# Delta-rule sample path: the state product K·S is formed directly in token-major layout, with masked keys and early V transposes

A Trainium2 kernel in raw Bass, reviewed for correctness before it was run.

## The reference

~~~python
import math
import jax, jax.numpy as jnp
from jax import lax
import numpy as np
D_MODEL = 1024
BATCH = 1
SEQ = 512
DEPTH = 1
DEC_BATCH = 8
DEC_SEQ = 8
PAST_LEN = 4096
PAGE_SIZE = 128
N_MEM = 256
CONV_CH = 512
CONV_K = 31
DN_HEADS = 4
DN_DK = 128
DN_DV = 128
DN_QK = DN_HEADS * DN_DK
DN_V = DN_HEADS * DN_DV
QKV_W = 2 * DN_QK + DN_V
SHORT_K = 4
CHUNK = 64
X_HEADS = 4
X_HEAD_DIM = D_MODEL // X_HEADS
D_FF = 4 * D_MODEL
DEEPNORM_ALPHA = (2 * DEPTH) ** 0.25
DEEPNORM_BETA = (8 * DEPTH) ** -0.25
LN_EPS = 1e-5
RMS_EPS = 1e-6
L2_EPS = 1e-6
IN_SIZES = (2 * CONV_CH, QKV_W, DN_V, DN_HEADS, DN_HEADS, D_MODEL, D_MODEL)
IN_OFFSETS = tuple(sum(IN_SIZES[:i + 1]) for i in range(len(IN_SIZES) - 1))
N_IN = sum(IN_SIZES)
kernel_name = 'hybrid_conformer_gdn_decode_step'
def layer_norm(x, g, b):
    xf = x.astype(jnp.float32)
    mu = xf.mean(-1, keepdims=True)
    var = jnp.square(xf - mu).mean(-1, keepdims=True)
    return ((xf - mu) * lax.rsqrt(var + LN_EPS) * g.astype(jnp.float32) + b.astype(jnp.float32)).astype(x.dtype)
def l2_norm(x):
    xf = x.astype(jnp.float32)
    return xf * lax.rsqrt(jnp.sum(xf * xf, -1, keepdims=True) + L2_EPS)
def causal_dwconv(hist, x, w):
    xx = jnp.concatenate([hist.astype(x.dtype), x], axis=1)
    y = lax.conv_general_dilated(xx, w.astype(x.dtype)[:, None, :], (1,), 'VALID',
                                 dimension_numbers=('NWC', 'WIO', 'NWC'),
                                 feature_group_count=x.shape[-1])
    return y, xx[:, xx.shape[1] - (w.shape[0] - 1):]
def to_chunks(t, B, n, C, pad):
    t = t.astype(jnp.float32)
    t = jnp.pad(t, [(0, 0), (0, pad)] + [(0, 0)] * (t.ndim - 2))
    t = t.reshape((B, n, C) + t.shape[2:])
    t = jnp.swapaxes(t, 2, 3)
    return jnp.moveaxis(t, 1, 0)
def gated_delta_rule(q, k, v, beta, logdecay, s0):
    B, L, H, DK = q.shape
    C = min(CHUNK, L)
    n = -(-L // C)
    pad = n * C - L
    qc, kc, vc = (to_chunks(t, B, n, C, pad) for t in (q, k, v))
    bc, gc = (to_chunks(t, B, n, C, pad) for t in (beta, logdecay))
    G = jnp.cumsum(gc, axis=-1)
    idx = jnp.arange(C)
    tril = idx[:, None] >= idx[None, :]
    strict = idx[:, None] > idx[None, :]
    diff = G[..., :, None] - G[..., None, :]
    decay_mat = jnp.where(tril, jnp.exp(jnp.where(tril, diff, 0.0)), 0.0)
    kk = jnp.einsum('nbhid,nbhjd->nbhij', kc, kc)
    A = jnp.where(strict, bc[..., :, None] * kk * decay_mat, 0.0)
    M = A + jnp.eye(C, dtype=jnp.float32)
    eG = jnp.exp(G)
    rhs = jnp.concatenate([(bc * eG)[..., None] * kc, bc[..., None] * vc], axis=-1)
    sol = lax.linalg.triangular_solve(M, rhs, left_side=True, lower=True, unit_diagonal=True)
    Wc, Uv = sol[..., :DK], sol[..., DK:]
    Aqk = jnp.einsum('nbhid,nbhjd->nbhij', qc, kc) * decay_mat
    eGC = jnp.exp(G[..., -1])
    k_tail = kc * jnp.exp(G[..., -1:] - G)[..., None]
    def step(S, xs):
        w_, uv_, q_, aqk_, eg_, egc_, kt_ = xs
        U = uv_ - jnp.einsum('bhck,bhkv->bhcv', w_, S)
        o = eg_[..., None] * jnp.einsum('bhck,bhkv->bhcv', q_, S) + jnp.einsum('bhij,bhjv->bhiv', aqk_, U)
        S = egc_[..., None, None] * S + jnp.einsum('bhck,bhcv->bhkv', kt_, U)
        return S, o
    s_fin, o = lax.scan(step, s0.astype(jnp.float32), (Wc, Uv, qc, Aqk, eG, eGC, k_tail))
    o = jnp.swapaxes(jnp.moveaxis(o, 0, 1), 2, 3).reshape(B, n * C, H, -1)[:, :L]
    return o, s_fin
def hybrid_layer(x, mem_k, mem_v, conv_hist, qkv_hist, s0, p):
    B, L, _ = x.shape
    proj = x @ p['w_in']
    glu, qkv, og, beta_raw, dec_raw, g_a, g_b = jnp.split(proj, IN_OFFSETS, axis=-1)
    glu = glu + p['b_glu']
    u = glu[..., :CONV_CH] * jax.nn.sigmoid(glu[..., CONV_CH:])
    cv, conv_new = causal_dwconv(conv_hist, u, p['w_dw'])
    cv = jax.nn.silu(layer_norm(cv + p['b_dw'], p['ln_conv_g'], p['ln_conv_b']))
    br_a = cv @ p['w_conv_out']
    qkv, qkv_new = causal_dwconv(qkv_hist, qkv, p['w_short'])
    qkv = jax.nn.silu(qkv)
    q, k, v = jnp.split(qkv, (DN_QK, 2 * DN_QK), axis=-1)
    q = l2_norm(q.reshape(B, L, DN_HEADS, DN_DK)) * (DN_DK ** -0.5)
    k = l2_norm(k.reshape(B, L, DN_HEADS, DN_DK))
    v = v.reshape(B, L, DN_HEADS, DN_DV)
    beta = jax.nn.sigmoid(beta_raw.astype(jnp.float32))
    logdecay = -jnp.exp(p['a_log'].astype(jnp.float32)) * jax.nn.softplus(
        dec_raw.astype(jnp.float32) + p['dt_bias'].astype(jnp.float32))
    o, s_new = gated_delta_rule(q, k, v, beta, logdecay, s0)
    o = o * lax.rsqrt(jnp.mean(o * o, -1, keepdims=True) + RMS_EPS) * p['dn_norm_g'].astype(jnp.float32)
    o = o * jax.nn.silu(og.reshape(B, L, DN_HEADS, DN_DV).astype(jnp.float32))
    br_b = o.reshape(B, L, DN_V).astype(x.dtype) @ p['w_dn_out']
    mixed = jax.nn.sigmoid(g_a) * br_a + jax.nn.sigmoid(g_b) * br_b
    h = layer_norm(DEEPNORM_ALPHA * x + mixed @ p['w_o'], p['ln1_g'], p['ln1_b'])
    xq = (h @ p['w_xq']).reshape(B, L, X_HEADS, X_HEAD_DIM)
    sc = jnp.einsum('blhd,bmhd->bhlm', xq, mem_k.astype(xq.dtype)).astype(jnp.float32) * (X_HEAD_DIM ** -0.5)
    pr = jax.nn.softmax(sc, axis=-1).astype(h.dtype)
    xo = jnp.einsum('bhlm,bmhd->blhd', pr, mem_v.astype(h.dtype)).reshape(B, L, D_MODEL) @ p['w_xo']
    h = layer_norm(DEEPNORM_ALPHA * h + xo, p['ln2_g'], p['ln2_b'])
    ff = jnp.square(jax.nn.relu(h @ p['w_ff1'])) @ p['w_ff2']
    y = layer_norm(DEEPNORM_ALPHA * h + ff, p['ln3_g'], p['ln3_b'])
    return y, conv_new, qkv_new, s_new
def setup_inputs(seed: int = 0) -> dict:
    key = jax.random.key(seed)
    ks = iter(jax.random.split(key, 48))
    def nrm(shape, scale):
        return jax.random.normal(next(ks), shape, jnp.float32) * scale
    def gain(n):
        return 1.0 + nrm((DEPTH, n), 0.05)
    dt = jnp.exp(jax.random.uniform(next(ks), (DEPTH, DN_HEADS), jnp.float32,
                                    minval=math.log(1e-3), maxval=math.log(1e-1)))
    w_mem_kv = jnp.concatenate([nrm((DEPTH, D_MODEL, D_MODEL), D_MODEL ** -0.5),
                                nrm((DEPTH, D_MODEL, D_MODEL), D_MODEL ** -0.5 * DEEPNORM_BETA)], axis=-1)
    return {
        'x_prompt': nrm((BATCH, SEQ, D_MODEL), 1.0),
        'x_sample': nrm((DEC_BATCH, DEC_SEQ, D_MODEL), 1.0),
        'mem_prompt': nrm((BATCH, N_MEM, D_MODEL), 1.0),
        'state_conv': nrm((DEPTH, DEC_BATCH, CONV_K - 1, CONV_CH), 0.5),
        'state_qkv_conv': nrm((DEPTH, DEC_BATCH, SHORT_K - 1, QKV_W), 1.0),
        'state_delta': nrm((DEPTH, DEC_BATCH, DN_HEADS, DN_DK, DN_DV), DN_DK ** -0.5),
        'cache_mem_k': nrm((DEPTH, DEC_BATCH, N_MEM, X_HEADS, X_HEAD_DIM), 1.0),
        'cache_mem_v': nrm((DEPTH, DEC_BATCH, N_MEM, X_HEADS, X_HEAD_DIM), DEEPNORM_BETA),
        'w_in': nrm((DEPTH, D_MODEL, N_IN), D_MODEL ** -0.5),
        'b_glu': nrm((DEPTH, 2 * CONV_CH), 0.02),
        'w_dw': nrm((DEPTH, CONV_K, CONV_CH), CONV_K ** -0.5),
        'b_dw': nrm((DEPTH, CONV_CH), 0.02),
        'ln_conv_g': gain(CONV_CH),
        'ln_conv_b': nrm((DEPTH, CONV_CH), 0.02),
        'w_conv_out': nrm((DEPTH, CONV_CH, D_MODEL), CONV_CH ** -0.5 * DEEPNORM_BETA),
        'w_short': nrm((DEPTH, SHORT_K, QKV_W), SHORT_K ** -0.5),
        'a_log': jnp.log(jax.random.uniform(next(ks), (DEPTH, DN_HEADS), jnp.float32, minval=1.0, maxval=16.0)),
        'dt_bias': dt + jnp.log(-jnp.expm1(-dt)),
        'dn_norm_g': gain(DN_DV),
        'w_dn_out': nrm((DEPTH, DN_V, D_MODEL), DN_V ** -0.5 * DEEPNORM_BETA),
        'w_o': nrm((DEPTH, D_MODEL, D_MODEL), D_MODEL ** -0.5 * DEEPNORM_BETA),
        'ln1_g': gain(D_MODEL),
        'ln1_b': nrm((DEPTH, D_MODEL), 0.02),
        'w_xq': nrm((DEPTH, D_MODEL, D_MODEL), D_MODEL ** -0.5),
        'w_mem_kv': w_mem_kv,
        'w_xo': nrm((DEPTH, D_MODEL, D_MODEL), D_MODEL ** -0.5 * DEEPNORM_BETA),
        'ln2_g': gain(D_MODEL),
        'ln2_b': nrm((DEPTH, D_MODEL), 0.02),
        'w_ff1': nrm((DEPTH, D_MODEL, D_FF), D_MODEL ** -0.5 * DEEPNORM_BETA),
        'w_ff2': nrm((DEPTH, D_FF, D_MODEL), D_FF ** -0.5 * DEEPNORM_BETA),
        'ln3_g': gain(D_MODEL),
        'ln3_b': nrm((DEPTH, D_MODEL), 0.02),
    }
def reference(x_prompt, x_sample, mem_prompt, state_conv, state_qkv_conv, state_delta, cache_mem_k, cache_mem_v,
              w_in, b_glu, w_dw, b_dw, ln_conv_g, ln_conv_b, w_conv_out, w_short, a_log, dt_bias, dn_norm_g,
              w_dn_out, w_o, ln1_g, ln1_b, w_xq, w_mem_kv, w_xo, ln2_g, ln2_b, w_ff1, w_ff2, ln3_g, ln3_b):
    B = x_prompt.shape[0]
    h_p, h_s = x_prompt, x_sample
    p_conv, p_qkv, p_delta, p_mk, p_mv = [], [], [], [], []
    s_conv, s_qkv, s_delta = [], [], []
    for l in range(DEPTH):
        p = dict(w_in=w_in[l], b_glu=b_glu[l], w_dw=w_dw[l], b_dw=b_dw[l], ln_conv_g=ln_conv_g[l],
                 ln_conv_b=ln_conv_b[l], w_conv_out=w_conv_out[l], w_short=w_short[l], a_log=a_log[l],
                 dt_bias=dt_bias[l], dn_norm_g=dn_norm_g[l], w_dn_out=w_dn_out[l], w_o=w_o[l],
                 ln1_g=ln1_g[l], ln1_b=ln1_b[l], w_xq=w_xq[l], w_xo=w_xo[l], ln2_g=ln2_g[l], ln2_b=ln2_b[l],
                 w_ff1=w_ff1[l], w_ff2=w_ff2[l], ln3_g=ln3_g[l], ln3_b=ln3_b[l])
        mk, mv = jnp.split(mem_prompt @ w_mem_kv[l], 2, axis=-1)
        mk = mk.reshape(B, N_MEM, X_HEADS, X_HEAD_DIM)
        mv = mv.reshape(B, N_MEM, X_HEADS, X_HEAD_DIM)
        h_p, c_new, q_new, d_new = hybrid_layer(
            h_p, mk, mv,
            jnp.zeros((B, CONV_K - 1, CONV_CH), x_prompt.dtype),
            jnp.zeros((B, SHORT_K - 1, QKV_W), x_prompt.dtype),
            jnp.zeros((B, DN_HEADS, DN_DK, DN_DV), jnp.float32), p)
        p_conv.append(c_new)
        p_qkv.append(q_new)
        p_delta.append(d_new.astype(x_prompt.dtype))
        p_mk.append(mk)
        p_mv.append(mv)
        h_s, c2, q2, d2 = hybrid_layer(h_s, cache_mem_k[l], cache_mem_v[l], state_conv[l],
                                       state_qkv_conv[l], state_delta[l], p)
        s_conv.append(c2.astype(state_conv.dtype))
        s_qkv.append(q2.astype(state_qkv_conv.dtype))
        s_delta.append(d2.astype(state_delta.dtype))
    return (h_p, h_s, jnp.stack(p_conv), jnp.stack(p_qkv), jnp.stack(p_delta), jnp.stack(p_mk), jnp.stack(p_mv),
            jnp.stack(s_conv), jnp.stack(s_qkv), jnp.stack(s_delta))
_drawn_inputs = setup_inputs
def setup_inputs(seed=0):
    import zlib
    import numpy as np
    out = dict(_drawn_inputs(seed))
    spreads = {}
    factors = {'b_dw': 8.0,
     'ln_conv_g': 8.0,
     'ln_conv_b': 36.781,
     'dn_norm_g': 8.0,
     'ln1_b': 2.828,
     'ln2_b': 2.725,
     'ln3_b': 2.745}
    for name, (base, spread) in spreads.items():
        noise = np.random.default_rng([zlib.crc32(name.encode()), seed]).standard_normal(out[name].shape)
        drawn = base * np.exp(spread * noise) if base else spread * noise
        out[name] = __import__('jax').numpy.asarray(drawn.astype(out[name].dtype))
    for name, factor in factors.items():
        out[name] = (out[name] * factor).astype(out[name].dtype)
    return out
~~~

## The kernel before

This version passed the check below.

Parts that the change does not touch are left out, as marked.

~~~python
import numpy as np
import concourse.bass as bass
from concourse import mybir
from concourse.alu_op_type import AluOpType as ALU
D_MODEL, SEQ, DEC_BATCH, DEC_SEQ, N_MEM = 1024, 512, 8, 8, 256
CONV_CH, CONV_K, SHORT_K = 512, 31, 4
HEADS, DK = 4, 128
X_HEADS, X_DIM = 4, 256
D_FF = 4 * D_MODEL
ALPHA = 2.0 ** 0.25
LN_EPS, RMS_EPS, L2_EPS = 1e-5, 1e-6, 1e-6
P = 128
SAMPLE = DEC_BATCH * DEC_SEQ
TOK = SEQ + SAMPLE
HALF = TOK // 2
KB = D_MODEL // P
RING, RAW = 4, 2
CT = CONV_CH // P
QT = 3 * HEADS
TILES = SEQ // P
CH, QH = CONV_K - 1, SHORT_K - 1
UP, US = CH + SEQ, CH + DEC_SEQ
RP, RS = QH + SEQ, QH + DEC_SEQ
QUARTERS = D_FF // D_MODEL
C_QKV, C_GLU, C_OG, C_GA, C_MIX, C_WO, C_MEM, C_XQ, C_XO, C_FF = 0, 12, 20, 24, 32, 48, 56, 72, 80, 88
CHUNKS = 152
O_QKV, O_GLU, O_OG, O_GA, O_GB, O_WO, O_MEM, O_XQ, O_XO, O_FF = 0, 12, 20, 24, 32, 40, 48, 64, 72, 80
FILL = C_MIX - C_GLU
SLICES = 4
GROUPS, GT = DEC_BATCH // 4, 4 * DEC_SEQ
WIDTHS = [("b_glu", 8), ("b_dw", 4), ("cg", 4), ("cb", 4), ("dng", 1), ("g1", 8), ("b1", 8), ("g2", 8), ("b2", 8),
          ("g3", 8), ("b3", 8), ("w_dw", CT * CONV_K), ("w_short", QT * SHORT_K), ("a_log", 4), ("dt_bias", 4)]
PAR = {n: sum(w for _, w in WIDTHS[:i]) for i, (n, _) in enumerate(WIDTHS)}
NPAR = sum(w for _, w in WIDTHS)
LEVELS = [1, 2, 4, 8, 16, 32, 64]
def build(nc, A):
    f32, f32r = mybir.dt.float32, mybir.dt.float32r
    ACT = mybir.ActivationFunctionType
    X = mybir.AxisListType.X
    mul, add, sub = ALU.mult, ALU.add, ALU.subtract
    BASE, KIB = 16512, 1024
    R0, R1, R2, R3 = 48, 84, 120, 156
    def at(name, kib, shape, dtype=f32):
        return nc.alloc_sbuf_tensor_at(name, shape, dtype, offset=BASE + int(kib * KIB))
    def pair(name, kib, n=KB, w=TOK):
# ... lines 46 to 53 left out
    x = pair("x", R0)
    kv = at("kv", R0, [P, 4, 2 * X_HEADS * N_MEM])
    h2 = pair("h2", R0)
    shift = at("shift", R0, [P, KB, TOK])
    xraw = at("xraw", R1 + 18, [P, KB, TOK])
    u = at("u", R1, [P, CT, UP + DEC_BATCH * US])
    sga = at("sga", R1 + 18, [P, KB, TOK])
    memraw = at("memraw", R1, [P, KB, N_MEM])
    mem = pair("mem", R1 + 8, KB, N_MEM)
    ao = pair("ao", R1)
    qraw = at("qraw", R2, [P, QT, RP + DEC_BATCH * RS])
    qhist = at("qhist", R2 + 28.5, [P, QT, DEC_BATCH * QH])
    qlast = at("qlast", R2 + 30, [P, QT, (1 + DEC_BATCH) * QH])
    dl = at("dl", R2, [P, 2, 8, SEQ])
    sst = [at(f"sst{h}", R2 + (h + 1) % HEADS * 4, [P, DEC_BATCH, DK]) for h in range(HEADS)]
    sw = at("sw", R2 + 16, [P, 8, HEADS, SAMPLE])
    sktm = at("sktm", R2 + 20, [P, DEC_BATCH, DK])
    skt = at("skt", R2 + 24, [P, HEADS, DK])
    sz = at("sz", R2 + 26, [P, HEADS, DK])
    sld = at("sld", R2 + 26, [P, HEADS, DK])
    su = at("su", R2 + 28, [P, HEADS, DK])
    szt = at("szt", R2 + 30, [P, HEADS, SAMPLE])
    tmp = at("tmp", R2, [P, 2, TOK])
    nrm = at("nrm", R2 + 4.5, [P, 2, TOK])
    cv_sq = at("cv_sq", R2 + 9, [P, CT, TOK])
    lmask = at("lmask", R2 + 32, [P, len(LEVELS), P])
    mixed = pair("mixed", R2)
    h1 = pair("h1", R2)
    hid = pair("hid", R2)
    qkv = at("qkv", R3, [P, QT, TOK])
    z = (at("z_hi", R1, [P, KB, TOK], f32r), at("z_lo", R3, [P, KB, TOK], f32r))
    gb = at("gb", R3 + 18, [P, 2, TOK])
    mx = at("mx", R3 + 22.5, [P, 2, 2, TOK])
    res = at("res", R3, [P, KB, TOK])
    aq = at("aq", R3, [P, KB, TOK])
    mk = at("mk", R3 + 18, [P, KB, N_MEM])
    mv = at("mv", R3 + 26, [P, 2, D_MODEL])
    ht = at("ht", R3 + 18, [P, 2, TOK])
    hs = at("hs", R3 + 22.5, [P, 2, TOK])
    sgate = at("sgate", R3 + 27, [P, HEADS, TOK])
    cv = at("cv", R3 + 36, [P, CT, TOK])
    l2s, l2r = cv[:, 2:4], sgate[:, 0:2]
    bdr = at("bdr", R3 + 36, [8, TOK])
# ... lines 97 to 119 left out
    ps = [nc.alloc_psum_tensor(f"bank{i}", [P, 512], f32) for i in range(8)]
    HALVES = (slice(0, HALF), slice(HALF, TOK))
    PT, ST, SL = slice(0, SEQ), slice(SEQ, TOK), slice(0, SAMPLE)
# ... lines 123 to 130 left out
    rms_sq = (sig[:, 0], sig[:, 1], tmp[:, 0], tmp[:, 1])
    def tiled(a, n=P):
        return a.rearrange("p (c i) -> p c i", i=n)
    def u_s(j):
        return u[:, j, UP:].rearrange("p (b t) -> p b t", t=US)
    K_, V_, NB_, QK_, X_, Y_, P_, W_ = range(8)
    S_NB, S_QK, S_X, S_Y, S_P, S_W, S_D, S_E = range(8)
# ... lines 138 to 140 left out
    def S(name):
        if name not in sems:
            sems[name] = nc.alloc_semaphore(name)
# ... lines 144 to 148 left out
    N_STORES = 1 + 1 + 2 * CT + 2 + KB
    CONSTS = 13
# ... lines 151 to 159 left out
    WHOLE = ((slice(0, TOK), (0, 1), 0, 2),)
    BY_HALF = ((HALVES[0], (0,), 0, 1), (HALVES[1], (1,), 1, 1))
    def ln_step(name, what, steps, part, k):
        return ln(name, what, 2 * steps, part[2] * steps + k * part[3])
    class Chain:
        def __init__(self, eng, name, start=0):
            self.eng, self.sem, self.n, self.start = eng, S(name), 0, start
        def step(self, ins):
            self.n += 1
            ins.then_inc(self.sem, 1)
        def wait(self, back=0):
            if self.n > back:
                self.eng.wait_ge(self.sem, self.start + self.n - back)
        def __call__(self, ins):
            self.step(ins)
            self.wait()
    block_ctx = nc.Block()
    block = block_ctx.__enter__()
    @block.sync
    def _(sp):
# ... lines 180 to 207 left out
        for h in range(HEADS):
            sp.dma_start(sst[h][:], A["sdelta"][:, h]).then_inc(S("sst_loaded"), 16)
        weights(C_GLU + 8, C_WO + 4)
        sp.wait_ge(gemm_done, C_WO)
# ... lines 212 to 229 left out
    def _(pool):
# ... lines 231 to 247 left out
        lo_parts(0, C_GLU + 8)
        pool.wait_ge(S("s_scaled"), 2)
        pool.wait_ge(S("s_yz"), 1)
        for h in range(HEADS):
            if h:
                pool.wait_ge(S("s_ds"), h)
            nc.gpsimd.tensor_tensor(sktm[SL], rep(skt[SL, h], DEC_BATCH), bc(same8[SL], DK), mul).then_inc(S("s_ktm"), 1)
        lo_parts(C_GLU + 8, C_FF + RING)
        for part in BY_HALF:
# ... lines 257 to 266 left out
    def _(pe):
        SPANS = ((0, HALF), (HALF, TOK))
# ... lines 269 to 340 left out
        T = nc.tensor
# ... lines 342 to 364 left out
        nc.tensor.matmul(ps[7][SL, 80:84], lhsT=triu8[SL], rhs=ld[SL, TILES], start=True, stop=True)\
            .then_inc(S("g_done"), 1)
        between(4)
        pe.wait_ge(S("l2_inv"), 1)
        pe.wait_ge(S("gcol_ready"), 1)
        for i in range(2 * HEADS):
            if i >= 2:
                pe.wait_ge(S("l2_done"), i - 1)
            spread((ps[6], ps[7]) if i % 2 == 0 else (ps[4], ps[5]), i, l2r[:, 0]).then_inc(S("l2_bc"), 1)
        pe.wait_ge(S("sld_ready"), 1)
        for h in range(HEADS):
            ins = T.matmul(ps[4][:, h * SAMPLE:(h + 1) * SAMPLE], lhsT=sld[SL, h], rhs=triu8[SL], start=True, stop=True)
        ins.then_inc(S("s_products"), 1)
        for h in range(HEADS):
            k, q = qkv[:, HEADS + h, ST], qkv[:, h, ST]
            T.matmul(ps[5][SL, h * SAMPLE:(h + 1) * SAMPLE], lhsT=k, rhs=k, start=True, stop=True)
            ins = T.matmul(ps[5][SL, (4 + h) * SAMPLE:(5 + h) * SAMPLE], lhsT=k, rhs=q, start=True, stop=True)
        ins.then_inc(S("s_products"), 1)
        for h in range(HEADS):
            ins = T.transpose(ps[6][SL, h * DK:(h + 1) * DK], qkv[:, HEADS + h, ST], ident)
        ins.then_inc(S("s_products"), 1)
        between(4)
        def sw_all(bank, a, b, width=SAMPLE, off=0):
            for h in range(HEADS):
                ins = T.matmul(bank[SL, off + h * width:off + (h + 1) * width], lhsT=a(h), rhs=b(h), start=True,
                               stop=True)
            return ins
        for n in range(3):
            pe.wait_ge(S("s_as"), n + 1)
            if n > 0:
                pe.wait_ge(S("s_xy"), 2 * n)
            sw_all(ps[4], lambda h: sw[SL, S_W, h], lambda h: sw[SL, S_X, h] if n else ident[SL, SL])\
                .then_inc(S("s_ax"), 1)
            between()
            if n > 0:
                pe.wait_ge(S("s_p"), n)
                sw_all(ps[5], lambda h: sw[SL, S_Y, h], lambda h: sw[SL, S_P, h])
                sw_all(ps[5], lambda h: sw[SL, S_P, h], lambda h: sw[SL, S_Y, h], off=256).then_inc(S("s_xax"), 1)
                between()
        pe.wait_ge(S("sst_loaded"), 16 * HEADS)
        pe.wait_ge(S("s_scaled"), 2)
        for h in range(HEADS):
            for b in range(DEC_BATCH):
                ins = T.matmul(ps[6][:, h * SAMPLE + 8 * b:h * SAMPLE + 8 * b + 8], lhsT=sst[h][:, b],
                               rhs=qkv[:, HEADS + h, SEQ + 8 * b:SEQ + 8 * b + 8], start=True, stop=True)
        ins.then_inc(S("s_ks"), 1)
        between()
        pe.wait_ge(S("s_zt"), 1)
        for h in range(HEADS):
            ins = T.transpose(ps[7][SL, h * DK:(h + 1) * DK], szt[:, h], ident)
        ins.then_inc(S("s_ztt"), 1)
        between()
        pe.wait_ge(S("s_z"), 1)
        pe.wait_ge(S("s_xy"), 6)
        sw_all(ps[4], lambda h: sw[SL, S_Y, h], lambda h: sz[SL, h], width=DK).then_inc(S("s_yz"), 1)
        between()
        pe.wait_ge(S("s_u"), 1)
        for h in range(HEADS):
            T.matmul(ps[5][:, h * SAMPLE:(h + 1) * SAMPLE], lhsT=su[SL, h], rhs=sw[SL, S_QK, h], start=True, stop=False,
                     skip_group_check=True)
            for b in range(DEC_BATCH):
                ins = T.matmul(ps[5][:, h * SAMPLE + 8 * b:h * SAMPLE + 8 * b + 8], lhsT=sst[h][:, b],
                               rhs=qkv[:, h, SEQ + 8 * b:SEQ + 8 * b + 8], start=False, stop=(b == DEC_BATCH - 1),
                               skip_group_check=True)
        ins.then_inc(S("s_o"), 1)
        between()
        for h in range(HEADS):
            pe.wait_ge(S("s_ktm"), h + 1)
            if h > 0:
                pe.wait_ge(S("s_new"), 3 * h)
            else:
                pe.wait_ge(S("s_z"), 1)
            for b in range(DEC_BATCH):
                ins = T.matmul(ps[6 + b // 4][:, (b % 4) * DK:(b % 4 + 1) * DK], lhsT=sktm[SL, b],
                               rhs=su[SL, h], start=True, stop=True)
            ins.then_inc(S("s_ds"), 1)
            between()
        pe.wait_ge(S("s_new"), 3 * HEADS)
        pe.wait_ge(S("s_otaken"), 1)
        for pr in range(2):
            HH = range(2)
            q = [tiled(qkv[:, 2 * pr + hh, PT]) for hh in HH]
            k = [tiled(qkv[:, HEADS + 2 * pr + hh, PT]) for hh in HH]
            v = [tiled(qkv[:, 2 * HEADS + 2 * pr + hh, PT]) for hh in HH]
            b0, b1 = (ps[4], ps[6]), (ps[5], ps[7])
            def four(bank, a, b, tr=False):
                for c in range(TILES):
                    o = bank[:, c * P:(c + 1) * P]
                    ins = T.transpose(o, a(c), ident) if tr else T.matmul(o, lhsT=a(c), rhs=b(c), start=True, stop=True)
                return ins
            for hh in HH:
                pe.wait_ge(S("ldb"), at_head(pr, hh))
                if pr:
# ... lines 458 to 672 left out
    def _(act):
        A_ = nc.scalar.activation
        def split(c, turns=0):
            act.wait_ge(raw_loaded[c % RAW], turns * 16 + 16 * (c // RAW + 1))
            A_(whi[:, c % RING], raw[:, c % RAW], ACT.Copy).then_inc(hi_ready, 1)
        def store(dst, src):
            act.dma_start(dst, src).then_inc(stored, 16)
        split(0)
        for kb in range(KB):
            if kb % 2 == 0:
                act.wait_ge(S(f"x_loaded{kb // 2}"), 16)
            A_(x[0][:, kb], xraw[:, kb], ACT.Copy).then_inc(S("in_hi"), 1)
        for c in range(1, RING):
            split(c)
        act.wait_ge(S("par_loaded"), 48)
        A_(bdw[0][:], wbd[:], ACT.Copy).then_inc(S("bdw_split"), 1)
        act.wait_ge(S("q_pad"), 2)
        with act.Fori(0, QT // RING) as g:
            for s in range(RING):
# ... lines 692 to 696 left out
                A_(qraw[:, bass.ds(j, 1), RP:].rearrange("p o (b t) -> p (o b) t", t=RS)[:, :, QH:],
                   tiled(hi[:, SEQ - HALF:HALF], DEC_SEQ), ACT.Copy).then_inc(taken[s % 2], 1)
                split(RING + s, 2 * g)
                act.wait_ge(S("q_conv"), g * (8 * RING) + 8 * (s + 1))
# ... lines 701 to 737 left out
        for h, half in enumerate(HALVES):
            A_(bdr[:, half], ps[4 + h][0:8, 0:HALF], ACT.Copy).then_inc(S("bd_rows"), 1)
        act.wait_ge(S("consts"), CONSTS)
        act.wait_ge(S("q_silu"), 2 * HEADS)
        ch = Chain(act, "act_own")
        for i in range(2 * HEADS):
            if i >= 2:
                act.wait_ge(S("l2_sum"), i - 1)
            A_(l2s[:, i % 2], qkv[:, i], ACT.Square).then_inc(S("l2_sq"), 1)
            if i == 3:
                act.wait_ge(S("dve_own"), 5)
                ch(A_(sp1, sp1, ACT.Exp))
                A_(nega, par[:, PAR["a_log"]:PAR["a_log"] + 4], ACT.Exp).then_inc(S("exp_ready"), 1)
            if i == 5:
                act.wait_ge(S("sp_plus1"), 1)
                A_(sp1, sp1, ACT.Ln).then_inc(S("ln_ready"), 1)
        act.wait_ge(S("l2_sum"), 2 * HEADS)
        for h, half in enumerate(HALVES):
            A_(l2r[0:8, 0, half], ps[4 + h][0:8, 0:HALF], ACT.Sqrt, bias=eps_l2[0:8]).then_inc(S("l2_root"), 1)
        A_(beta, bd[:, :, 0:4], ACT.Sigmoid).then_inc(S("beta_ready"), 1)
        between(SLICES + 2)
        act.wait_ge(S("qraw_free"), 1)
        store(A["qlast"][:], qlast[:])
        between(2)
        act.wait_ge(S("s_gd"), 4)
        ch = Chain(act, "act_own", 1)
        ch.step(A_(sw[:, S_E], ps[4][:, 0:4 * SAMPLE], ACT.Exp))
        ch.step(A_(sw[SL, S_D], sw[SL, S_D], ACT.Exp))
        between(4)
        between()
        for n in range(1, 3):
            act.wait_ge(S("s_ax"), n + 1)
            A_(sw[SL, S_P], ps[4][SL, 0:4 * SAMPLE], ACT.Copy).then_inc(S("s_p"), 1)
            between(2)
        between()
        act.wait_ge(S("s_ztt"), 1)
        A_(sz[SL], ps[7][SL, :], ACT.Copy).then_inc(S("s_z"), 1)
        between(2)
        act.wait_ge(S("s_o"), 1)
        A_(qkv[:, 2 * HEADS:, ST], tiled(ps[5][:, 0:4 * SAMPLE], SAMPLE), ACT.Copy).then_inc(S("s_otaken"), 1)
        between()
        for h in range(HEADS):
            act.wait_ge(S("s_new"), 3 * (h + 1))
            act.dma_start(A["sdelta_out"][:, h], sst[h][:])\
                .then_inc(S("states_out" if h < HEADS - 1 else "last_state_out"), 16)
            between()
        for pr in range(2):
            b0 = (ps[4], ps[6])
            for hh in range(2):
                act.wait_ge(S("gd"), TILES * at_head(pr, hh))
                A_(dl[:, hh, P_], b0[hh][:, :], ACT.Exp).then_inc(S("egrow"), 1)
                A_(dl[:, hh, W_], dl[:, hh, W_], ACT.Exp).then_inc(S("decay"), 1)
            between(3)
            act.wait_ge(S("last_state_out"), 16)
            for hh in range(2):
                act.wait_ge(S("vt"), at_head(pr, hh))
                A_(dl[:, hh, V_], b0[hh][:, :], ACT.Copy).then_inc(S("vt_taken"), 1)
            between(2)
            for n in range(1, len(LEVELS)):
                for hh in range(2):
                    act.wait_ge(S("ax"), at_level(pr, n, hh))
                    A_(dl[:, hh, P_], b0[hh][:, :], ACT.Copy).then_inc(S("p_ready"), 1)
                between(2)
            for c in range(TILES):
# ... lines 802 to 812 left out
        for h in range(HEADS):
            A_(rms_sq[h], qkv[:, 2 * HEADS + h], ACT.Square).then_inc(S("norm_sq"), 1)
        act.wait_ge(S("s_new_p"), at_tile(1, TILES - 1, 1))
        store(A["pdelta_out"][:], pst[:])
# ... lines 817 to 830 left out
        for h in range(HEADS):
            act.wait_ge(S("rms_out"), h + 1)
            A_(z[0][:, CT + h], qkv[:, 2 * HEADS + h], ACT.Copy).then_inc(S("z_hi"), 1)
        for j in range(CT):
            act.wait_ge(S("cv_silu"), j + 1)
            A_(z[0][:, j], cv[:, j], ACT.Copy).then_inc(S("z_hi"), 1)
            if j < 2:
                cv_sigmoid(j + 2)
# ... lines 839 to 846 left out
        def mixed_hi(c, m, again=0):
# ... lines 848 to 850 left out
            act.wait_ge(S("mixed"), mm + 1)
            A_(mixed[0][:, bass.ds(mm, 1)], mx[:, m % 2, 0:1], ACT.Copy).then_inc(S("mixed_hi"), 1)
        act.wait_ge(S("z_lo"), KB)
        gate_b(C_MIX, 0)
# ... lines 855 to 890 left out
        for kb in range(KB):
            A_(mem[0][:, kb], memraw[:, kb], ACT.Copy).then_inc(S("in_hi"), 1)
        squares("ln1", C_WO, 1, 2)
        for i in range(KB):
# ... lines 895 to 897 left out
            act.wait_ge(gemm_done, c + 1)
            A_(mk[:, i], out_pair(i)[0][:, 0:N_MEM], ACT.Copy).then_inc(taken[i % 2], 1)
            split(c + RING)
            if i > 4:
                ln_affine("ln1", "g1", "b1", i - 5, h1)
        for i in range(0, KB, 2):
            c = C_MEM + KB + i
            act.wait_ge(gemm_done, c + 2)
            for mb in range(2):
                A_(mv[:, mb, i * P:(i + 2) * P], out_pair(mb)[0][:, 0:2 * P], ACT.Copy).then_inc(taken[mb], 1)
            split(c + RING)
            split(c + RING + 1)
# ... lines 910 to 932 left out
        def flipped(h):
# ... lines 934 to 936 left out
            for mb in range(2):
                A_(apt[:, mb], ps[4 + mb][:, :], ACT.Copy).then_inc(S("att_pt"), 1)
        def out_hi(h):
            act.wait_ge(S("att_o"), h + 1)
            for d in range(2):
                A_(ao[0][:, 2 * h + d, PT], ps[6 + d][:, :], ACT.Copy).then_inc(S("ao_hi"), 1)
        def sample_exps(g):
            act.wait_ge(S("s_max"), 3 * (g + 1))
# ... lines 945 to 1010 left out
    def _(dve):
        V = nc.vector
        for kb in range(KB):
            dve.wait_ge(S("in_hi"), kb + 1)
            V.tensor_tensor(x[1][:, kb], xraw[:, kb], x[0][:, kb].bitcast(f32), sub).then_inc(S("in_lo"), 1)
        dve.wait_ge(S("bdw_split"), 1)
        V.tensor_tensor(bdw[1][:], wbd[:], bdw[0][:].bitcast(f32), sub).then_inc(S("bdw_split"), 1)
        dve.wait_ge(S("in_lo"), KB)
        dve.wait_ge(S("par_loaded"), 48)
# ... lines 1020 to 1022 left out
        def conv_taps(ch, weight, src_p, src_s, dst_p, dst_s, taps, bias=None):
            for k in taps:
                for src, dst in ((src_p, dst_p), (src_s, dst_s)):
                    ch.wait(1)
                    w = weight(k)
                    if k == 0:
# ... lines 1029 to 1032 left out
        with dve.Fori(0, QT // RING) as g:
            for s in range(RING):
# ... lines 1035 to 1040 left out
                conv_taps(ch, lambda k: par[:, bass.ds(wcol + k, 1)],
# ... lines 1042 to 1044 left out
                          out[:, :, ST].rearrange("p o (b t) -> p (o b) t", t=DEC_SEQ), range(SHORT_K))
                ch.wait()
                dve.wait_ge(S("q_sig"), g * RING + s + 1)
                o = out.rearrange("p o t -> p (o t)")
                V.tensor_tensor(o, o, sig[:, s % 2], mul).then_inc(S("q_silu"), 1)
        V.tensor_copy(qlast[:, :, 0:QH], qraw[:, :, SEQ:RP])
        V.tensor_copy(qlast[:, :, QH:].rearrange("p j (b t) -> p j b t", t=QH),
                      qraw[:, :, RP:].rearrange("p j (b t) -> p j b t", t=RS)[:, :, :, DEC_SEQ:]).then_inc(S("qraw_free"), 1)
        dve.wait_ge(S("consts"), CONSTS)
        dve.wait_ge(S("cst_loaded"), 16 * (2 + CT))
# ... lines 1055 to 1064 left out
        def filler():
            for f in range(FILL):
# ... lines 1067 to 1069 left out
                if c < C_OG and f % 2:
# ... lines 1071 to 1078 left out
                    V.scalar_tensor_tensor(u_s(i)[:, :, CH:], tiled(hi[:, SEQ - HALF:HALF], DEC_SEQ), bias,
                                           tiled(sig[:, i % 2, ST], DEC_SEQ), add, mul).then_inc(taken[1], 1)
                    dve.wait_ge(taken[1], O_GLU // 2 + i + 1)
                    written[0] += 1
# ... lines 1083 to 1094 left out
        own = ch = Chain(dve, "dve_own")
        dve.wait_ge(S("par_loaded"), 48)
        ch(V.memset(bd, 0.0))
        dve.wait_ge(S("bd_flip"), 1)
        V.tensor_copy(bd[:, 0:TILES], ps[6][:, 0:32].rearrange("p (t c) -> p t c", c=8))
        ch(V.tensor_copy(bd[SL, TILES], ps[6][SL, 32:40]))
        ch(V.tensor_tensor(sp0, bd[:, :, 4:8], rep(par[:, PAR["dt_bias"]:PAR["dt_bias"] + 4], 5), add))
        ch(V.tensor_scalar(sp1, sp0, -1.0, None, mul))
        ch(V.tensor_tensor(sp1, sp0, sp1, ALU.min))
        ch = own
        dve.wait_ge(S("exp_ready"), 1)
        V.tensor_scalar(sp1, sp1, 1.0, None, add).then_inc(S("sp_plus1"), 1)
        ch(V.tensor_scalar(nega, nega, -1.0, None, mul))
        ch(V.tensor_scalar(sp0, sp0, 0.0, None, ALU.max))
        dve.wait_ge(S("ln_ready"), 1)
        ch(V.tensor_tensor(sp0, sp0, sp1, add))
        V.tensor_tensor(ld, sp0, rep(nega, 5), mul).then_inc(S("ld_ready"), 1)
        dve.wait_ge(S("g_done"), 1)
        V.tensor_copy(gcol[SL, TILES], ps[7][SL, 80:84])
        V.tensor_copy(gcol[:, 0:TILES], ps[7][:, 64:80].rearrange("p (t c) -> p t c", c=4))\
            .then_inc(S("gcol_ready"), 1)
        dve.wait_ge(S("l2_root"), 2)
        V.reciprocal(l2r[0:8, 0], l2r[0:8, 0]).then_inc(S("l2_inv"), 1)
        between(SLICES + 2)
        for i in range(2 * HEADS):
            dve.wait_ge(S("l2_bc"), i + 1)
            for h, half in enumerate(HALVES):
                ins = V.scalar_tensor_tensor(qkv[:, i, half], ps[6 - 2 * (i % 2) + h][:, 0:HALF],
                                             DK ** -0.5 if i < HEADS else 1.0, qkv[:, i, half], mul, mul)
            ins.then_inc(S("l2_done"), 1)
        dve.wait_ge(S("gcol_ready"), 1)
        dve.wait_ge(S("ld_ready"), 1)
        dve.wait_ge(S("l2_done"), 2 * HEADS)
        dve.wait_ge(stored, 16)
        dve.wait_ge(S("beta_ready"), 1)
        V.tensor_copy(sld[SL], bc(ld[SL, TILES], DK)).then_inc(S("sld_ready"), 1)
        V.memset(pst[:], 0.0).then_inc(S("pst_zero"), 1)
        dve.wait_ge(S("s_products"), 1)
        for h in range(HEADS):
            V.tensor_scalar(sw[SL, S_D, h], ps[4][SL, h * SAMPLE:(h + 1) * SAMPLE], gcol[SL, TILES, h:h + 1], 0.0,
                            sub, ALU.min).then_inc(S("s_gd"), 1)
        between(2, 1)
        dve.wait_ge(S("act_own"), 3)
        D, E = sw[SL, S_D], sw[:, S_E]
        ch(V.tensor_tensor(D, D, rep(triu8[SL], HEADS), mul))
        ch.step(V.tensor_reduce(stail[SL], D.rearrange("p h (b t) -> p h b t", t=DEC_SEQ)[:, :, :, DEC_SEQ - 1], X, add))
        ch.step(V.tensor_copy(seglast, E.rearrange("p h (b t) -> p h b t", t=DEC_SEQ)[:, :, :, DEC_SEQ - 1]))
        dve.wait_ge(S("s_products"), 2)
        ch(V.tensor_tensor(sw[SL, S_NB], tiled(ps[5][SL, 0:256], SAMPLE), D, mul))
        ch(V.tensor_tensor(sw[SL, S_NB], sw[SL, S_NB], bc(beta[SL, TILES], SAMPLE), mul))
        ch.step(V.tensor_tensor(sw[SL, S_QK], tiled(ps[5][SL, 256:512], SAMPLE), D, mul))
        dve.wait_ge(S("s_products"), 3)
        ch(V.tensor_tensor(skt[SL], tiled(ps[6][SL, :]), bc(stail[SL], DK), mul))
        V.tensor_tensor(qkv[:, 0:HEADS, ST], qkv[:, 0:HEADS, ST], E, mul).then_inc(S("s_scaled"), 1)
        V.tensor_tensor(qkv[:, HEADS:2 * HEADS, ST], qkv[:, HEADS:2 * HEADS, ST], E, mul).then_inc(S("s_scaled"), 1)
        between(4)
        for n in range(3):
            if n:
                dve.wait_ge(S("s_ax"), n)
                dve.wait_ge(S("s_xy"), 2 * n)
            V.tensor_tensor(sw[SL, S_W], sw[SL, S_NB], rep(lmask[SL, n, SL], HEADS), mul).then_inc(S("s_as"), 1)
            if n:
                between()
            if n == 0:
                dve.wait_ge(S("s_as"), 1)
                dve.wait_ge(S("s_ax"), 1)
                V.tensor_tensor(sw[SL, S_X], rep(ident[SL, SL], HEADS), tiled(ps[4][SL, 0:256], SAMPLE), sub)\
                    .then_inc(S("s_xy"), 1)
                V.tensor_tensor(sw[SL, S_Y], rep(ident[SL, SL], HEADS), sw[SL, S_W], sub).then_inc(S("s_xy"), 1)
            else:
                dve.wait_ge(S("s_xax"), n)
                for i, k in enumerate((S_X, S_Y)):
                    V.tensor_tensor(sw[SL, k], sw[SL, k], tiled(ps[5][SL, 256 * i:256 * (i + 1)], SAMPLE), sub)\
                        .then_inc(S("s_xy"), 1)
                dve.wait_ge(S("s_xy"), 2 * (n + 1))
            between()
        dve.wait_ge(S("s_ks"), 1)
        V.tensor_tensor(szt[:], qkv[:, 2 * HEADS:, ST], tiled(ps[6][:, 0:256], SAMPLE), sub).then_inc(S("s_zt"), 1)
        between(2)
        dve.wait_ge(S("s_yz"), 1)
        V.tensor_tensor(su[SL], tiled(ps[4][SL, :]), bc(beta[SL, TILES], DK), mul).then_inc(S("s_u"), 1)
        between(2)
        ch.wait()
        for h in range(HEADS):
            if h == 0:
                dve.wait_ge(S("s_o"), 1)
            V.tensor_tensor(sst[h][:], sst[h][:], bc(seglast[:, h], DK), mul).then_inc(S("s_new"), 1)
            dve.wait_ge(S("s_new"), 3 * h + 1)
            dve.wait_ge(S("s_ds"), h + 1)
            for i in range(2):
                half = sst[h][:, 4 * i:4 * i + 4]
                V.tensor_tensor(half, half, tiled(ps[6 + i][:, :]), add).then_inc(S("s_new"), 1)
            between(1, 1)
        dve.wait_ge(S("s_otaken"), 1)
        dve.wait_ge(S("s_new"), 3 * HEADS)
        dve.wait_ge(S("states_out"), 16 * (HEADS - 1))
        for pr in range(2):
            b0, b1 = (ps[4], ps[6]), (ps[5], ps[7])
            for hh in range(2):
# ... lines 1194 to 1204 left out
            for hh in range(2):
                h = 2 * pr + hh
                dve.wait_ge(S("decay"), at_head(pr, hh))
                D, E = dt(hh, W_), dt(hh, P_)
# ... lines 1209 to 1211 left out
                dve.wait_ge(S("kk"), at_head(pr, hh))
                V.tensor_tensor(dt(hh, NB_), tiled(b1[hh][:, :]), D, mul).then_inc(S("nb_raw"), 1)
                dve.wait_ge(S("nb_raw"), at_head(pr, hh))
                ch.step(V.tensor_tensor(dt(hh, NB_), dt(hh, NB_), bc(beta[:, 0:TILES, h], P), mul))
                dve.wait_ge(S("qk"), at_head(pr, hh))
                V.tensor_tensor(dt(hh, QK_), tiled(b0[hh][:, :]), D, mul).then_inc(S("qk_taken"), 1)
            def blocks_of(n):
                for hh in range(2):
# ... lines 1220 to 1223 left out
                    V.tensor_tensor(dt(hh, W_), dt(hh, NB_), rep(lmask[:, n], TILES), mul).then_inc(S("as_ready"), 1)
            ch.wait()
            blocks_of(0)
            for hh in range(2):
                dve.wait_ge(S("as_ready"), at_level(pr, 0, hh))
                V.tensor_tensor(dt(hh, Y_), rep(ident, TILES), dt(hh, W_), sub).then_inc(S("y_first"), 1)
            for hh in range(2):
                h = 2 * pr + hh
                dve.wait_ge(S("kt"), at_head(pr, hh))
                dve.wait_ge(S("last_state_out"), 16)
                ch.wait()
                ch.step(V.tensor_tensor(dt(hh, K_), tiled(b1[hh][:, :]), bc(etail[:, hh], P), mul))
                for w in (HEADS + h, h):
                    V.tensor_tensor(qkv[:, w, PT], qkv[:, w, PT], dl[:, hh, P_], mul).then_inc(S("scaled"), 1)
            for hh in range(2):
                dve.wait_ge(S("y_first"), at_head(pr, hh))
                dve.wait_ge(S("ax"), at_level(pr, 0, hh))
                V.tensor_tensor(dt(hh, X_), rep(ident, TILES), tiled(b0[hh][:, :]), sub).then_inc(S("xy"), 2)
            dve.wait_ge(S("xy"), 2 * at_level(pr, 0, 1))
            blocks_of(1)
            between(4, 3)
            for n in range(1, len(LEVELS)):
                between()
                for hh in range(2):
                    dve.wait_ge(S("xy"), 2 * at_level(pr, n - 1, hh))
                    if n < len(LEVELS) - 1:
                        dve.wait_ge(S("xax"), (pr * 5 + n - 1) * 2 + hh + 1)
                        V.tensor_tensor(dt(hh, X_), dt(hh, X_), tiled(b1[hh][:, :]), sub).then_inc(S("xy"), 1)
                        dve.wait_ge(S("yay"), (pr * 6 + n - 1) * 2 + hh + 1)
                        V.tensor_tensor(dt(hh, Y_), dt(hh, Y_), tiled(b0[hh][:, :]), sub).then_inc(S("xy"), 1)
                    else:
                        dve.wait_ge(S("yay"), (pr * 6 + n - 1) * 2 + hh + 1)
                        V.tensor_tensor(dt(hh, Y_), dt(hh, Y_), tiled(b0[hh][:, :]), sub).then_inc(S("xy"), 2)
                if n < len(LEVELS) - 1:
                    blocks_of(n + 1)
                between()
            for c in range(TILES):
                for hh in range(2):
                    dve.wait_ge(S("ks"), at_tile(pr, c, hh))
                    V.tensor_tensor(dt(hh, P_)[:, c], dt(hh, V_)[:, c], b0[hh][:, 0:DK], sub).then_inc(S("z_ready"), 1)
                between()
                for hh in range(2):
# ... lines 1266 to 1277 left out
        wide_taps(len(todo), CT)
        chc.wait()
        def variance(ch, mean, var, work, rows=slice(0, P), part=WHOLE[0]):
            for h in part[1]:
# ... lines 1282 to 1300 left out
        for j in range(CT):
            for h, half in enumerate(HALVES):
                ch.step(V.tensor_tensor(cv[:, j, half], cv[:, j, half], ps[4 + h][:, 0:HALF], sub))
            ch.wait(1)
            V.tensor_tensor(cv[:, j, HALVES[0]], cv[:, j, HALVES[0]], ps[6][:, 0:HALF], mul)
            ch.wait()
            V.tensor_tensor(cv[:, j, HALVES[1]], cv[:, j, HALVES[1]], ps[7][:, 0:HALF], mul).then_inc(S("cv_norm"), 1)
        def rms(h):
            o = qkv[:, 2 * HEADS + h]
            dve.wait_ge(S("n_bc"), h + 2)
            for i, half in enumerate(HALVES):
                ch.step(V.scalar_tensor_tensor(o[:, half], ps[4 + 2 * (h % 2) + i][:, 0:HALF], pc("dng"), o[:, half],
                                               mul, mul))
            ch.wait()
            V.tensor_tensor(o, o, sgate[:, h], mul).then_inc(S("rms_out"), 1)
        def z_lo(i, j, src):
            dve.wait_ge(S("z_hi"), i + 1)
            V.tensor_tensor(z[1][:, j], src, z[0][:, j].bitcast(f32), sub).then_inc(S("z_lo"), 1)
        rms(0)
        for h in range(1, HEADS):
# ... lines 1321 to 1331 left out
        def mix(c, m, again=0):
# ... lines 1333 to 1341 left out
            V.tensor_tensor(b[:, 0, HALVES[1]], ps[7][:, 0:HALF], gb[:, m % 2, HALVES[1]], mul)\
                .then_inc(S("mix_free"), 1)
            ch.wait()
            dve.wait_ge(S("mix_free"), mm + 2)
            V.tensor_tensor(a, a, b, add).then_inc(S("mixed"), 1)
# ... lines 1347 to 1361 left out
        def residual(name, c0, o0, old, first=0, last=2, halved=False):
            def block(g, s):
# ... lines 1364 to 1372 left out
                ins.then_inc(taken[s % 2], 1)
                ch.wait()
                dve.wait_ge(taken[s % 2], g * 2 + (o0 + s) // 2 + 1)
                V.scalar_tensor_tensor(r, old[1][:, bass.ds(j, 1)].bitcast(f32), ALPHA, r, mul, add)\
# ... lines 1377 to 1413 left out
        def normalise(name, parts, out=None):
            def lo(j):
                dve.wait_ge(*ln_step(name, "aff", KB, part, j + 1))
                V.tensor_tensor(out[1][:, j], res[:, j], out[0][:, j].bitcast(f32), sub).then_inc(S("ln_out"), part[3])
            for part in inverse_std(name, parts):
                for j in range(KB):
                    r = res[:, j, part[0]]
                    V.tensor_tensor(r, r, lns[:, 0, part[0]], sub).then_inc(S("ln_norm"), part[3])
                    dve.wait_ge(*ln_step(name, "norm", 2 * KB, part, 2 * j + 1))
                    V.tensor_tensor(r, r, lns[:, 1, part[0]], mul).then_inc(S("ln_norm"), part[3])
# ... lines 1424 to 1428 left out
        for kb in range(KB):
            dve.wait_ge(S("in_hi"), KB + kb + 1)
            V.tensor_tensor(mem[1][:, kb], memraw[:, kb], mem[0][:, kb].bitcast(f32), sub).then_inc(S("in_lo"), 1)
        residual("ln1", C_WO, O_WO, x, 1, 2)
        normalise("ln1", WHOLE, h1)
# ... lines 1434 to 1488 left out
        for i in range(4):
            ch.step(V.memset(own_mask[:, i, i * DEC_SEQ:(i + 1) * DEC_SEQ], 1.0))
        ch.wait()
        own_queries(0)
        maxima(0)
# ... lines 1494 to 1522 left out
        def quarter(q, last=False):
            for n in range(KB):
# ... lines 1525 to 1527 left out
                dve.wait_ge(S("hid_hi"), q * KB + n + 1)
                V.tensor_tensor(hid[1][:, n], hs[:, n % 2], hid[0][:, n].bitcast(f32), sub).then_inc(S("hid_lo"), 1)
            for j in range(KB):
                halved = last and j == KB - 1
# ... lines 1532 to 1578 left out
def kernel(**inputs):
# ... lines 1580 to 1601 left out
    vectors = {
# ... lines 1603 to 1607 left out
        "a_log": np.tile(a["a_log"], (P, 1)), "dt_bias": np.tile(a["dt_bias"], (P, 1)),
# ... lines 1609 to 1634 left out
    aps = {n: nc.dram_tensor(n, v.shape, f32, kind="ExternalInput").ap() for n, v in arrays.items()}
    aps.update({n: nc.dram_tensor(n, s, f32, kind="ExternalOutput").ap() for n, s in outputs.items()})
# ... lines 1637 to 1648 left out
~~~

## The change

The sample branch used to compute K·S with channels on partitions, subtract it from V, transpose the difference through PSUM and copy it back before the solve. The change removes that serial transpose. V is transposed early, alongside the K transposes, and copied to `sz`. Keys are expanded into per-sequence masked copies (`kown`), so eight accumulating matmuls per head give K·S with tokens on partitions, and one subtraction finishes `sz`.

~~~diff
--- before.py
+++ after.py
@@ -71,9 +71,10 @@
     skt = at("skt", R2 + 24, [P, HEADS, DK])
     sz = at("sz", R2 + 26, [P, HEADS, DK])
     sld = at("sld", R2 + 26, [P, HEADS, DK])
     su = at("su", R2 + 28, [P, HEADS, DK])
-    szt = at("szt", R2 + 30, [P, HEADS, SAMPLE])
+    kown = at("kown", R1 + 18, [P, HEADS, DEC_BATCH, SAMPLE])
+    own8 = at("own8", R1 + 26, [P, DEC_BATCH, SAMPLE])
     tmp = at("tmp", R2, [P, 2, TOK])
     nrm = at("nrm", R2 + 4.5, [P, 2, TOK])
     cv_sq = at("cv_sq", R2 + 9, [P, CT, TOK])
     lmask = at("lmask", R2 + 32, [P, len(LEVELS), P])
@@ -382,8 +383,11 @@
         ins.then_inc(S("s_products"), 1)
         for h in range(HEADS):
             ins = T.transpose(ps[6][SL, h * DK:(h + 1) * DK], qkv[:, HEADS + h, ST], ident)
         ins.then_inc(S("s_products"), 1)
+        for h in range(HEADS):
+            ins = T.transpose(ps[7][SL, h * DK:(h + 1) * DK], qkv[:, 2 * HEADS + h, ST], ident)
+        ins.then_inc(S("s_products"), 1)
         between(4)
         def sw_all(bank, a, b, width=SAMPLE, off=0):
             for h in range(HEADS):
                 ins = T.matmul(bank[SL, off + h * width:off + (h + 1) * width], lhsT=a(h), rhs=b(h), start=True,
@@ -402,20 +406,16 @@
                 sw_all(ps[5], lambda h: sw[SL, S_P, h], lambda h: sw[SL, S_Y, h], off=256).then_inc(S("s_xax"), 1)
                 between()
         pe.wait_ge(S("sst_loaded"), 16 * HEADS)
         pe.wait_ge(S("s_scaled"), 2)
+        pe.wait_ge(S("k_own"), 1)
         for h in range(HEADS):
             for b in range(DEC_BATCH):
-                ins = T.matmul(ps[6][:, h * SAMPLE + 8 * b:h * SAMPLE + 8 * b + 8], lhsT=sst[h][:, b],
-                               rhs=qkv[:, HEADS + h, SEQ + 8 * b:SEQ + 8 * b + 8], start=True, stop=True)
+                ins = T.matmul(ps[6][SL, h * DK:(h + 1) * DK], lhsT=kown[:, h, b], rhs=sst[h][:, b], start=(b == 0),
+                               stop=(b == DEC_BATCH - 1))
         ins.then_inc(S("s_ks"), 1)
-        between()
-        pe.wait_ge(S("s_zt"), 1)
-        for h in range(HEADS):
-            ins = T.transpose(ps[7][SL, h * DK:(h + 1) * DK], szt[:, h], ident)
-        ins.then_inc(S("s_ztt"), 1)
-        between()
-        pe.wait_ge(S("s_z"), 1)
+        between(2)
+        pe.wait_ge(S("s_z"), 2)
         pe.wait_ge(S("s_xy"), 6)
         sw_all(ps[4], lambda h: sw[SL, S_Y, h], lambda h: sz[SL, h], width=DK).then_inc(S("s_yz"), 1)
         between()
         pe.wait_ge(S("s_u"), 1)
@@ -431,10 +431,8 @@
         for h in range(HEADS):
             pe.wait_ge(S("s_ktm"), h + 1)
             if h > 0:
                 pe.wait_ge(S("s_new"), 3 * h)
-            else:
-                pe.wait_ge(S("s_z"), 1)
             for b in range(DEC_BATCH):
                 ins = T.matmul(ps[6 + b // 4][:, (b % 4) * DK:(b % 4 + 1) * DK], lhsT=sktm[SL, b],
                                rhs=su[SL, h], start=True, stop=True)
             ins.then_inc(S("s_ds"), 1)
@@ -762,17 +760,17 @@
         act.wait_ge(S("s_gd"), 4)
         ch = Chain(act, "act_own", 1)
         ch.step(A_(sw[:, S_E], ps[4][:, 0:4 * SAMPLE], ACT.Exp))
         ch.step(A_(sw[SL, S_D], sw[SL, S_D], ACT.Exp))
+        act.wait_ge(S("s_products"), 4)
+        A_(sz[SL], ps[7][SL, :], ACT.Copy).then_inc(S("s_z"), 1)
         between(4)
         between()
         for n in range(1, 3):
             act.wait_ge(S("s_ax"), n + 1)
             A_(sw[SL, S_P], ps[4][SL, 0:4 * SAMPLE], ACT.Copy).then_inc(S("s_p"), 1)
             between(2)
         between()
-        act.wait_ge(S("s_ztt"), 1)
-        A_(sz[SL], ps[7][SL, :], ACT.Copy).then_inc(S("s_z"), 1)
         between(2)
         act.wait_ge(S("s_o"), 1)
         A_(qkv[:, 2 * HEADS:, ST], tiled(ps[5][:, 0:4 * SAMPLE], SAMPLE), ACT.Copy).then_inc(S("s_otaken"), 1)
         between()
@@ -1112,8 +1110,12 @@
         dve.wait_ge(S("g_done"), 1)
         V.tensor_copy(gcol[SL, TILES], ps[7][SL, 80:84])
         V.tensor_copy(gcol[:, 0:TILES], ps[7][:, 64:80].rearrange("p (t c) -> p t c", c=4))\
             .then_inc(S("gcol_ready"), 1)
+        ch(V.memset(own8[:], 0.0))
+        for b in range(DEC_BATCH):
+            ch.step(V.memset(own8[:, b, b * DEC_SEQ:(b + 1) * DEC_SEQ], 1.0))
+        ch.wait()
         dve.wait_ge(S("l2_root"), 2)
         V.reciprocal(l2r[0:8, 0], l2r[0:8, 0]).then_inc(S("l2_inv"), 1)
         between(SLICES + 2)
         for i in range(2 * HEADS):
@@ -1166,11 +1168,17 @@
                 for i, k in enumerate((S_X, S_Y)):
                     V.tensor_tensor(sw[SL, k], sw[SL, k], tiled(ps[5][SL, 256 * i:256 * (i + 1)], SAMPLE), sub)\
                         .then_inc(S("s_xy"), 1)
                 dve.wait_ge(S("s_xy"), 2 * (n + 1))
+            if n == 1:
+                dve.wait_ge(S("s_scaled"), 2)
+                shape = [P, HEADS, DEC_BATCH, SAMPLE]
+                V.tensor_tensor(kown[:], qkv[:, HEADS:2 * HEADS, ST].unsqueeze(2).broadcast_to(shape),
+                                own8[:].unsqueeze(1).broadcast_to(shape), mul).then_inc(S("k_own"), 1)
             between()
         dve.wait_ge(S("s_ks"), 1)
-        V.tensor_tensor(szt[:], qkv[:, 2 * HEADS:, ST], tiled(ps[6][:, 0:256], SAMPLE), sub).then_inc(S("s_zt"), 1)
+        dve.wait_ge(S("s_z"), 1)
+        V.tensor_tensor(sz[SL], sz[SL], tiled(ps[6][SL, :]), sub).then_inc(S("s_z"), 1)
         between(2)
         dve.wait_ge(S("s_yz"), 1)
         V.tensor_tensor(su[SL], tiled(ps[4][SL, :]), bc(beta[SL, TILES], DK), mul).then_inc(S("s_u"), 1)
         between(2)
~~~

## The check

The check is the build for the chip, then a run in the instruction-level simulator with its race detector on. The run must end, and the outputs must be finite and agree with the reference within bounds. The ways it can end:

A. it passes
B. a data race: two accesses to the same memory (SBUF, PSUM or DRAM) that nothing orders, a PSUM bank conflict among them
C. a semaphore race: a wait that different increments can meet, or an increment or clear that is not ordered with a wait and can change what the wait sees
D. deadlock or hang: instructions wait on each other for ever, whether the build finds the cycle, the simulator stops, or the run times out
E. NaN or inf turns up in an output or on the way
F. wrong values: finite, but they differ from the reference by more than the check allows
G. a read of memory that was never written or still holds another tile's data, or an access out of bounds
H. the build refuses the kernel: no space, an operand or instruction that the hardware rules do not allow, or a check of the builder such as low-precision accumulation
I. the chip stops the program with an error

## The review, before the run

**SBUF placement.** `kown` is 4·8·64·4 B = 8 KiB at R1+18 to R1+26, and `own8` is 2 KiB at R1+26 to R1+28. `u` ends near R1+13.2.
- `xraw` shares the range. DVE waits `in_lo` for all KB before its first memset, and ACT's reads precede that through `in_hi`.
- `sga` also shares it. The filler has FILL·SLICES = 80 slices, and the g_a chunks start at f = 12, slice 48. The masked product runs after about 17 slices, and the whole sample section uses 25 on ACT and DVE.
- A later ACT write to `sga` follows `gemm_done` from PE, PE follows `k_own`, and that follows DVE's read of `own8`. The chain is closed.

**`sz` written earlier.** It aliases `sld` at R2+26. PE reads `sld` for the first `s_products` increment. ACT writes `sz` only after `act.wait_ge(S("s_products"), 4)`. PE issues all four increments with no wait between them, so this wait adds no cycle.

**Bank 7.** The earlier contents are the `g` columns and the l2 broadcast for i = 6. DVE takes both before `sld_ready`, which PE awaits. The V transposes fill all 512 columns on 64 partitions, so the ACT copy reads nothing unwritten. The next writer is `s_ds`. Its dropped `s_z` wait is covered by `pe.wait_ge(S("s_z"), 2)` ahead of `s_yz`.

**Bank 6.** The K transposes are read into `skt` before `s_scaled` reaches 2, which PE awaits before the new product. DVE's subtraction reads the result after `s_ks`, and PE rewrites the bank only after `s_z` = 2.

**Accumulation.** Each head runs `start=(b == 0)` through `stop=(b == DEC_BATCH - 1)` on one 64×128 region. The Trainium skill's "PSUM — Partial Sum Buffer" says a starting matmul clears written bits over the whole bank and quadrants but not the data. Heads run one after another, so head h+1's start finds head h already complete.

**`s_z` counting.** ACT adds one and DVE adds one. DVE's wait for 1 precedes its own increment, so only ACT can meet it. PE's wait for 2 needs both. `bdw_split` already follows this pattern.

**Same-engine order on DVE.** The zero memset of `own8` is waited before the ones, and `ch.wait()` closes the eight steps. The product waits `s_scaled` 2 for the scaled K. The nine extra `dve_own` increments come after ACT's absolute wait for 5, which is met by the fifth chained op. No other absolute wait on that semaphore is visible.

**Filler balance and deadlock.** PE keeps the same total: 1+1 became `between(2)`. ACT loses only the `s_ztt` wait. DVE's counts are unchanged. PE's two slices now run right after `s_ks`, which DVE needs, along with ACT's copy of V, to produce `s_z`. `k_own` is raised in trip n = 1 and awaited by PE after its loop, and DVE needs nothing from beyond that point to reach it.

**Other readers.** The V transposes read unscaled V, and DVE scales only Q and K. ACT overwrites V's sample columns after `s_o`, which follows the transposes on PE. `sktm` still waits for `s_yz`.

**Operand rules.** The masked product has three free dims per operand: `[4,8,64]` with one zero step in each input. "DVE: scalar operands, raw-bit mode, write accounting and state across instructions" gives tensor-tensor three 3-D patterns, and an operand's partition count is carried separately. Both SBUF inputs start at partition 0. The subtraction takes one PSUM input.

**Numerics.** out[t,v] = Σ_b Σ_k K[k,t]·own8[b,t]·S_b[k,v]. The mask leaves only the token's own sequence, so the value matches the old product and the other terms add exact zeros. K carries the exp(G) factor as before.

**Least trusted place.** The alias of `kown` and `own8` with `sga`, because the filler body and some allocations are left out. The slice count leaves about 30 slices of margin.

Chances: A 89%, B 4%, C 1%, D 1%, E 1%, F 1%, G 1%, H 2%, I 0%.

Forecast: A

## The result

The version passed the check.

## Which parts matter

Each of these was run through the same check:

- the change without its part at lines 766 to 766 (from `between(4)`) of the kernel before: deadlocked ("DeadlockException: Deadlock detected! / simulate(): machine quiescent with 19 timeline(s) still parked — deadlock: /   core 0 I-11423: parked on SemWait { wait: SyncWait { sync_type: semaphore, id: 103, ant_name: Some("lo_ready"), wait_mode: sem_ge_reg, wait_value: None, wait_reg: Some("SP_tmp_211") }, receive_overhead_ns: 0 }")

## Why

**`s_z` now has two producers, and one run bears on it.** ACT copies V out of bank 7 with `A_(sz[SL], ps[7][SL, :], ACT.Copy).then_inc(S("s_z"), 1)`. DVE then subtracts with `V.tensor_tensor(sz[SL], sz[SL], tiled(ps[6][SL, :]), sub).then_inc(S("s_z"), 1)`. DVE's `dve.wait_ge(S("s_z"), 1)` stands before its own increment, so only ACT can meet it. PE's `pe.wait_ge(S("s_z"), 2)` needs both.

**The run without the lines inserted ahead of ACT's `between(4)` deadlocked.** The old ACT copy after `s_ztt` is also gone in that version, so no ACT instruction raises `s_z`. In code order:
- DVE passes `s_ks` and parks on `s_z` 1, ahead of the subtraction that would raise it.
- PE has raised `s_ks` and reaches `s_z` 2, ahead of the matmuls that raise `s_yz`.
- Pool has finished `lo_parts(0, C_GLU + 8)` and waits at `pool.wait_ge(S("s_yz"), 1)`, ahead of `lo_parts(C_GLU + 8, C_FF + RING)`.

The printed message names a wait on `lo_ready`. That fits later weight chunks that Pool never prepares, so it is a symptom downstream of `s_z`. The register name `SP_tmp_211` suggests that the wait sits on the sync engine; the bodies of `weights` and `lo_parts` are left out, so this is not settled.

**Bank 7 and the `sz`/`sld` alias.** Both start at R2+26. PE reads `sld` in the matmuls behind the first `s_products` increment, and the V transposes raise the fourth. ACT's `act.wait_ge(S("s_products"), 4)` therefore orders both the old read of `sld` and the new contents of bank 7. A wait for 3 would let ACT read bank 7 while the transposes may still be writing it (not run).

The next writer of bank 7 is the `s_ds` product. PE's earlier wait for `s_z` 2 already includes ACT's read, so the removed `pe.wait_ge(S("s_z"), 1)` had become redundant.

**Bank 6.** The K transposes are read into `skt` before DVE raises `s_scaled` to 2. PE awaits that value before it overwrites the bank with K·S.

**The sum over sequences.** Each head opens with `start=(b == 0)` and closes at b = 7. In copy b, `own8` leaves only the eight token columns of sequence b nonzero, so for each token the other seven products add zeros. On a chip, `start=True` on every b would keep only the last sequence's product (not run).

**The masked keys.** `dve.wait_ge(S("s_scaled"), 2)` makes the product read K already multiplied by `E`. Dropping `pe.wait_ge(S("k_own"), 1)` would leave PE's read of `kown` without its direct order (not run).

**Reuse of R1+18.** `xraw` is finished before DVE's `in_lo` wait for KB. The g_a filler starts at slice (24 − 12)·4 = 48. The sample section ends at slice 25 on ACT and DVE, if `between(n)` runs n slices.

**What is not settled.** Only one part was removed. The other waits rest on reading plus the pass of the whole version. No timing is shown, so the benefit is not established.

## On a chip

The page "PSUM — Partial Sum Buffer" of the Trainium skill supports the accumulation pattern: a starting matmul clears written bits over the bank and quadrants it touches but not the data, so finished heads in bank 6 keep their values. Nothing shown runs this version on a chip, so its numbers and its speed there remain open.

## The review in hindsight

The forecast was right. The step that a run bears on is the count on `s_z`: "DVE's wait for 1 precedes its own increment, so only ACT can meet it. PE's wait for 2 needs both." The run without the ACT copy deadlocked, as that count implies. The review also found that the dropped `s_z` wait ahead of `s_ds` was covered by the stronger one ahead of `s_yz`.

One count was loose. The review put the masked product "after about 17 slices". On DVE the calls are 6 + 2 + 4, then one in trip n = 0 and one before the product in trip n = 1. That makes 14 if `between(n)` runs n slices; 17 is the total after the loop. The error is on the safe side of slice 48 and changes nothing.

The review named the alias with `sga` as the least trusted place. No run tested it separately, so there the evidence is the pass of the whole version.

## What to carry to other kernels

When a producer moves to an earlier point on another engine, recount every semaphore it raises, and check for each wait which engines' increments can meet its count. Here removing one of the two producers of `s_z` stalled the kernel. The printed wait was on a different semaphore, so trace a deadlock message back through code order to the increment that is missing. When several heads share a PSUM bank and quadrant and each opens its group with a start, finish one accumulation group before the next one starts, because a start clears the written bits of the whole bank in the quadrants it writes.
